# A change to a kernel

A Trainium2 kernel in raw Bass. Each change is traced through the code before it is run; then its result is given, and at the end why.

## The inputs

From the reference program:

~~~python
D_MODEL = 1024
BATCH = 1
SEQ = 1024
DEPTH = 2
A_HEADS = 4
A_QK_DIM = 64
A_V_DIM = 2 * A_QK_DIM
A_QK_COLS = A_HEADS * 2 * A_QK_DIM
A_WIDTH = A_HEADS * A_V_DIM
ROPE_THETA = 500000.0
ROPE_DIM = A_QK_DIM // 4
Q_BLOCK = 128
NEG_INF = -1e30
C_WIDTH = 512
CONV_WIDTH = 3
R_HEADS = 4
R_QK_DIM = 64
R_V_DIM = 2 * R_QK_DIM
R_QK_COLS = R_HEADS * R_QK_DIM
R_WIDTH = R_HEADS * R_V_DIM
R_CHUNK = 128
RET_THETA = 10000.0
N_BRANCH = 3
BRANCH_WIDTH = 512
EPS = 1e-6
SPLIT_SIZES = (A_QK_COLS, A_QK_COLS, A_WIDTH, A_WIDTH,
               C_WIDTH, C_WIDTH, C_WIDTH, C_WIDTH,
               R_QK_COLS, R_QK_COLS, R_WIDTH, R_WIDTH,
               N_BRANCH * D_MODEL)
IN_COLS = sum(SPLIT_SIZES)
D_MIX = D_MODEL
CONV_WIDTH_2 = D_MIX // 4
CONV_GROUPS = 4
CONV_K = 31
MLA_HEADS = 8
MLA_NOPE = 64
MLA_ROPE = 32
MLA_QK = MLA_NOPE + MLA_ROPE
MLA_V = 64
MLA_WIDTH = MLA_HEADS * MLA_V
Q_LORA = 768
KV_LORA = 256
ROPE_THETA_2 = 10000.0
SG_HEADS = 4
SG_CHUNK = 128
def setup_inputs(seed=0):
    out = dict(first_inputs(seed))
    for name, value in second_inputs(seed + 1).items():
        if name != "x":
            out[name + "_2"] = value
    return out
def setup_inputs(seed=0):
    import zlib
    import numpy as np
    out = dict(_drawn_inputs(seed))
    spreads = {}
    factors = {'attn_subln_g': 8.0,
     'final_norm_g': 3.452,
     'conv_b_2': 4.823,
     'conv_ln_g_2': 35.232,
     'conv_ln_b_2': 64.0,
     'conv_pw_b_2': 45.36,
     'q_norm_g_2': 4.593,
     'qk_q_g_2': 5.279,
     'qk_k_g_2': 4.459,
     'sg_ln_g_2': 64.0,
     'sg_ln_b_2': 200.0,
     'sg_b_2': 6.468,
     'branch_norm_g_2': 5.282}
    for name, (base, spread) in spreads.items():
        noise = np.random.default_rng([zlib.crc32(name.encode()), seed]).standard_normal(out[name].shape)
        drawn = base * np.exp(spread * noise) if base else spread * noise
        out[name] = __import__('jax').numpy.asarray(drawn.astype(out[name].dtype))
    for name, factor in factors.items():
        out[name] = (out[name] * factor).astype(out[name].dtype)
    return out
~~~

## The kernel

This version passes the check below. Parts that the changes do not touch are left out, as marked.

~~~python
from contextlib import ExitStack
import numpy as np
import concourse.bass as bass
from concourse import mybir
F32 = mybir.dt.float32
F32R = mybir.dt.float32r
BF16 = mybir.dt.bfloat16
ALU = mybir.AluOpType
ACT = mybir.ActivationFunctionType
AX_X = mybir.AxisListType.X
class Group:
    pass
P = 128
SEQ, D_MODEL, DEPTH = 1024, 1024, 2
KT = D_MODEL // P
NT = SEQ // P
HALF = SEQ // 2
EPS = 1e-6
NEG = -1e30
HEADS = 4
A_QK = 64
B1_TILES = 4
R_CHUNK = 128
M_HEADS, M_NOPE, M_ROPE, M_V = 8, 64, 32, 64
M_QK = M_NOPE + M_ROPE
# ... lines 26 to 39 stand in the diff
B2_PRELUDE = [("q", 0, 0, 0), ("kv", 0, 0, 0), ("st", 0, 0, 0), ("ks", 0, 0, 0), ("q", 0, 1, 0), ("vt", 0, 0, 0),
              ("kv", 0, 1, 0), ("st", 0, 1, 0), ("ks", 0, 1, 0), ("q", 0, 0, 1), ("vt", 0, 1, 0), ("kv", 0, 0, 1),
              ("st", 0, 0, 1)]
B2_STEPS = [([], [("ks", 0, 0, 1)]),
# ... lines 44 to 92 left out
    for kind, h, half in all_pieces(B1_PRELUDE, B1_SLOTS, HEADS):
        if (kind in ("q", "k", "v", "z") or kind in EARLY) and half == 0:
# ... lines 95 to 124 left out
    for kind, p, sd, half in all_pair_pieces():
        if kind in ("q", "kv"):
# ... lines 127 to 141 left out
def uses_of_block1():
    a = [("s", h, q, c) for h in range(HEADS) for q in range(NT) for c in (0, 1)]
    t = []
    a += [x[0] for x in merge_panels(0)]
    a += conv_panels()
# ... lines 147 to 155 stand in the diff
    a = []
    for c in (0, 1):
# ... lines 158 to 183 left out
class Ring:
    def __init__(self, name, uses, sem, buffers=2):
# ... lines 186 to 188 left out
        self.filled_sem = sem(f"{name}_filled")
        self.drained_sem = [sem(f"{name}{b}_drained") for b in range(buffers)]
    def buf(self, use):
        return self.at[use] % self.buffers
    def filled(self, L, use, j=0):
        return self.filled_sem, L * self.n + self.at[use] + 1 + 2 * j
    def drained(self, L, use, j=0):
        u = self.at[use]
        return self.drained_sem[u % self.buffers], L * self.per[u % self.buffers] + u // self.buffers + 1 + j
    def before(self, use):
        return self.at[use] >= self.buffers
    def room(self, L, use, j=0):
        u = self.at[use]
        return self.drained_sem[u % self.buffers], L * self.per[u % self.buffers] + u // self.buffers + j
    def freed(self, use):
        return self.drained_sem[self.at[use] % self.buffers]
# ... lines 205 to 207 left out
class Tally:
    def __init__(self, sem, per_layer, before=0):
        self.sem, self.per, self.before = sem, per_layer, before
    def upto(self, L, k):
        return self.sem, L * self.per + k + self.before
class Chain:
    def __init__(self, sem, base=0):
        self.sem, self.k = sem, base
    def step(self, eng, ins):
        ins.then_inc(self.sem, 1)
        self.k += 1
        eng.wait_ge(self.sem, self.k)
# ... lines 220 to 247 left out
class K:
# ... lines 249 to 263 stand in the diff
            return top.enter_context(nc.semaphore(name))
        def sb(name, shape, dt=F32):
            return top.enter_context(nc.sbuf_tensor(name, shape, dt))
        X = sb("X", [P, KT, SEQ])
        Hhi = sb("Hhi", [P, KT, SEQ], F32R)
# ... lines 269 to 276 left out
        rope = sb("rope", [P, 2, SEQ])
# ... lines 278 to 281 left out
        psA = top.enter_context(nc.psum_tensor("psA", [P, 2, SEQ], F32))
        psT = top.enter_context(nc.psum_tensor("psT", [P, 2, SEQ], F32))
        env = Group()
        env.nc, env.x, env.par1, env.lamv, env.finalg, env.ng = nc, x, par1, lamv, finalg, ng
        env.par2, env.pww, env.sgw, env.sgb, env.consts = par2, pww, sgw, sgb, consts
        env.ropes, env.out, env.xs, env.X, env.Hhi, env.Hlo = ropes, out, xs, X, Hhi, Hlo
        env.Whi, env.Wlo, env.ident, env.ones, env.identb = Whi, Wlo, ident, ones, identb
        env.maskb, env.rope, env.epsc, env.psA, env.psT, env.sem, env.gg = maskb, rope, epsc, psA, psT, sem, gg
# ... lines 290 to 292 left out
        env.out_filled, env.x_ready = Tally(sem("out_filled"), 2 * KT), Tally(sem("x_ready"), 2 * KT)
        env.saved = [Tally(sem(f"saved{half}"), 16) for half in (0, 1)]
        env.sq_done, env.sq_added = Tally(sem("sq_done"), 2 * KT), Tally(sem("sq_added"), 2 * (KT - 1))
        env.summed, env.rstd = Tally(sem("summed"), 2), Tally(sem("rstd"), 2)
        env.h_scaled, env.h_hi, env.h_lo = (Tally(sem(n), 2 * KT) for n in ("h_scaled", "h_hi", "h_lo"))
        env.par2_in = sem("par2_in")
# ... lines 299 to 316 left out
        def _(pool):
# ... lines 318 to 320 left out
            for w_dram, panels, the_runs, base in parts:
                NP = len(panels)
                with pool.Fori(0, DEPTH) as L:
                    for p0, pairs, sizes, off in the_runs:
                        with pool.Fori(0, pairs) as i:
                            for b in (0, 1):
# ... lines 327 to 331 left out
                                pool.wait_ge(s.w_hi, L * NP + p0 + b + 1 + base + i * 2)
# ... lines 333 to 348 left out
def three_pass_half(pe, dst, whi, wlo, rhi, rlo, nk, M, half, begun, arrived=None):
# ... lines 350 to 361 left out
def three_pass(pe, ps, whi, wlo, rhi, rlo, nk, M, begun, first=True, last=True, arrived=None,
               order=None, tile_read=None):
    dst = halves(ps, M)
    order = order or range(nk)
    for k in order:
# ... lines 367 to 369 left out
        for w, r, end in ((whi, rhi, False), (whi, rlo, False), (wlo, rhi, True)):
            for h in (0, 1):
                mm = pe.matmul(dst[h], w[:, cols], r[k][:, h * HALF:(h + 1) * HALF],
                               start=first and k == order[0] and r is rhi and w is whi,
# ... lines 374 to 376 left out
                    begun = None
# ... lines 378 to 383 stand in the diff
def cols(half):
# ... lines 385 to 387 left out
def first_block(env):
    nc, X, Hhi, Hlo, rope, ident, ones = env.nc, env.X, env.Hhi, env.Hlo, env.rope, env.ident, env.ones
    psA, psT, identb, maskb, epsc = env.psA, env.psT, env.identb, env.maskb, env.epsc
    SCALE = A_QK ** -0.5
    with ExitStack() as ctx:
        def sem(name):
            return env.sem("b1_" + name)
        def sb(name, shape, dt=F32):
            return ctx.enter_context(nc.sbuf_tensor("b1_" + name, shape, dt))
        Bhi = sb("Bhi", [P, B1_TILES, SEQ], F32R)
        Blo = sb("Blo", [P, B1_TILES, SEQ], F32R)
        wk = sb("wk", [P, 8, SEQ])
        upad = sb("upad", [P, SEQ + 2])
        rraw = sb("rraw", [P, 2, SEQ])
        par = sb("par", [P, DEPTH, C1.n])
        cur = sb("cur", [P, C1.n])
        fing = sb("fing", [P, KT])
        lamraw = sb("lamraw", [P, DEPTH, 4 * A_QK])
# ... lines 406 to 413 stand in the diff
        rowsum = sb("rowsum", [P, 2, 2])
        inv = sb("inv", [P, 2, 2])
        tok = sb("tok", [P, 2, NT])
        first = sb("first", [P, SEQ])
        a_uses, t_uses = uses_of_block1()
        A = Ring("b1A", a_uses, env.sem)
        T = Ring("b1T", t_uses, env.sem)
        av, f = uses_of_attention(B1_PRELUDE, B1_SLOTS, HEADS)
        AV = Ring("b1AV", av, env.sem, 1)
        F = Ring("b1F", f, env.sem, 3)
# ... lines 424 to 427 left out
        NP = len(P1)
# ... lines 429 to 435 stand in the diff
            sem(n) for n in ("tok_rs", "y_ready", "y_turned", "x_turned", "x_copied"))
# ... lines 437 to 441 left out
        rotated = Tally(sem("rotated"), 4 * HEADS)
# ... lines 443 to 448 left out
        rk_scaled, r_rot = Tally(sem("rk_scaled"), HEADS // 2), Tally(sem("r_rot"), HEADS)
# ... lines 450 to 452 left out
        AQ, AK, AVAL, Z = [wk[:, 0], wk[:, 4]], [wk[:, 1], wk[:, 5]], [wk[:, 2], wk[:, 6]], wk[:, 3]
        RAW = wk[:, 7]
        HELD = {("cx", 0): wk[:, 0], ("cb", 0): wk[:, 1], ("cx", 1): wk[:, 2], ("cb", 1): wk[:, 7]}
        CX, CB = ([HELD.get((n, c), wk[:, t]) for c in range(B1_TILES)] for n, t in (("cx", 4), ("cb", 5)))
        CZ, CONV = wk[:, 6], wk[:, 3]
        GATES = (4, 0)
        WT = X[:, 0:4].rearrange("p a b -> p (a b)").rearrange("p (k q) -> p k q", k=NT)
        PR = [[X[:, 4], X[:, 5]], [X[:, 6], X[:, 7]]]
        TMP, ROT = upad[:, 2:2 + HALF], upad[:, 2 + HALF:]
        XT = [first[:], upad[:, 2:]] + [wk[:, t] for t in range(2, NT)]
        Y, JUNK = [rtab[:, 0:D_MODEL], rraw[:, 0]], psT[:, 1]
        GAIN, MASK = rraw[:, 1], lamt[:]
        SQSUM, SQSUM2, BACK = wk[:, 7], upad[:, 2:], [wk[:, 3 + n // 2, cols(n % 2)] for n in range(KT)]
        OUT, RSTD, ROOT2 = [psA[:, b, 0:HALF] for b in (0, 1)], psT[:, 1, HALF:], psT[:, 1, 0:HALF]
        SQ, SQ2, MEAN2, ROOT1 = (psT[:, 1, 0:HALF], psT[:, 0, 0:HALF]), psT[:, 0, HALF:], rraw[:, 0, 0:HALF], rraw[:, 0, HALF:]
        def scaled_tile(L, half, t):
# ... lines 469 to 476 stand in the diff
        ZE = rtab[:, K.zeta - K.dmask:K.decay - K.dmask].rearrange("p (h c) -> p h c", h=2)
        DEC = rtab[:, K.decay - K.dmask:]
# ... lines 479 to 486 left out
        def rotations(h, kind, half):
            done = [("q", 0), ("k", 0), ("q", 1), ("k", 1)] if h == 0 else [("q", 0), ("q", 1), ("k", 0), ("k", 1)]
            return 4 * h + done.index((kind, half)) + 1
        def head_rows(h):
            return slice((h % 2) * A_QK, (h % 2 + 1) * A_QK)
        def ring_of(use):
            return (A, psA) if use in A.at else (T, psT)
        def load_inputs(sp):
            sp.dma_start(ident[:], env.consts[:, K.ident:K.ident + P]).then_inc(consts_in, 16)
            for t in range(4):
# ... lines 497 to 503 stand in the diff
            if half:
# ... lines 505 to 515 left out
        env.last_sums = last_sums
        def tensor(pe):
            def panel(L, name, rhi, rlo, nk=KT, j=0, arrived=None):
                p = PAN1[name]
                pe.wait_ge(s.w_split, L * NP + p + 3 + j * 2)
                if A.before(name):
                    pe.wait_ge(*A.room(L, name, j))
                three_pass(pe, psA[:, A.buf(name)], env.Whi[:, p % 2], env.Wlo[:, p % 2],
                           [rhi[:, k] for k in range(nk)], [rlo[:, k] for k in range(nk)], nk, P, s.panel_begun)\
                    .then_inc(A.filled_sem, 1)
            def full(dst, lhsT, rhs, start=True, stop=True):
                for h in (0, 1):
                    c = slice(h * HALF, (h + 1) * HALF)
                    mm = pe.matmul(dst[:, c], lhsT, rhs[:, c], start=start, stop=stop)
                return mm
            def turn(dst, src, blocks):
# ... lines 532 to 542 stand in the diff
                    use = ("s", h, q, c)
                    if A.before(use):
                        pe.wait_ge(*A.room(L, use))
                if q == 0:
                    pe.wait_ge(*rotated.upto(L, 4 * h + 4))
# ... lines 548 to 553 left out
                for c in (0, 1):
                    dst = psA[:, A.buf(("s", h, q, c))]
                    pe.matmul(dst[:, q * P:n], identb[:], maskb[:], start=False, stop=True)\
                        .then_inc(A.filled_sem, 1)
            def piece(L, use):
# ... lines 559 to 564 left out
                kind, h, half = use
                c, psF = slice(half * HALF, (half + 1) * HALF), bank(use)
# ... lines 567 to 574 stand in the diff
                    pe.wait_ge(*F.room(L, use))
                if kind in ("q", "k", "v", "z") or kind in EARLY:
                    mm = three_pass_half(pe, psF, env.Whi[:, p % 2], env.Wlo[:, p % 2],
# ... lines 578 to 585 stand in the diff
                    pe.wait_ge(*a_sq.upto(L, 2 * h + half + 1))
                    mm = pe.matmul(psF, ones[:], TMP, start=True, stop=True)
                mm.then_inc(F.filled_sem, 1)
            def values(L, h, g):
                for use in F.last_of(("t", h, 4 * g + 3, g), ("vt", h, 1)):
                    pe.wait_ge(*F.drained(L, use))
                if AV.before((h, g)):
                    pe.wait_ge(*AV.room(L, (h, g)))
# ... lines 594 to 597 left out
                mm.then_inc(AV.filled_sem, 1)
            def attention(L):
                for use in B1_PRELUDE:
                    piece(L, use)
                    if L == 0 and use == ("q", 0, 0):
                        turn_normed((4, 5))
# ... lines 604 to 610 stand in the diff
                    pe.wait_ge(setup, 1)
                scores(L, 0, 0)
                for h in range(HEADS):
                    for q in range(NT):
                        if q + 1 < NT:
                            scores(L, h, q + 1)
# ... lines 617 to 625 left out
                        for use in turns(h, q):
                            k0 = 4 * use[-1]
                            pe.wait_ge(*F.room(L, use))
                            turn(bank(use), PR[q % 2][0][:, k0 * P:], min(4, q + 1 - k0)).then_inc(F.filled_sem, 1)
# ... lines 630 to 639 left out
            def turn_keys(L, pr):
                use = ("ks", pr)
                pe.wait_ge(*rk_scaled.upto(L, pr + 1))
                pe.wait_ge(*T.room(L, use))
                turn(psT[:, T.buf(use)], KZ, NT).then_inc(T.filled_sem, 1)
            def turn_values(L, h):
                use = ("rvt", h)
                pe.wait_ge(*A.drained(L, ("rv", h)))
                pe.wait_ge(*T.room(L, use))
                turn(psT[:, T.buf(use)], R_RAWV, NT).then_inc(T.filled_sem, 1)
            def chunk_scores(L, h):
                use, rows = ("rs", h), head_rows(h)
                ring, ps = ring_of(use)
                pe.wait_ge(*r_rot.upto(L, 2 * (h // 2) + 2))
                pe.wait_ge(*ring.room(L, use))
# ... lines 655 to 657 left out
                mm.then_inc(ring.filled_sem, 1)
            def chunk_states(L, h):
                use, rows = ("kv", h), head_rows(h)
                pe.wait_ge(*T.drained(L, ("rvt", h)))
                if h % 2 == 0:
                    pe.wait_ge(*T.drained(L, ("ks", h // 2)))
                pe.wait_ge(*T.room(L, use))
# ... lines 665 to 668 left out
                mm.then_inc(T.filled_sem, 1)
            def chunk_outputs(L, h):
                use, rows = ("ro", h), head_rows(h)
                ring, ps = ring_of(use)
                pe.wait_ge(*ring.room(L, use))
                pe.wait_ge(*ring_of(("rs", h))[0].drained(L, ("rs", h)))
                pe.wait_ge(*T.drained(L, ("kv", h)))
# ... lines 676 to 680 left out
                mm.then_inc(ring.filled_sem, 1)
            def head_squares(L, h):
                use = ("rss", h)
                pe.wait_ge(*r_sq.upto(L, h + 1))
                pe.wait_ge(*T.room(L, use))
                full(psT[:, T.buf(use)], ones[:], RSQ).then_inc(T.filled_sem, 1)
            def turn_normed(tiles):
                for t in tiles:
# ... lines 689 to 691 left out
                    turn(psA[:, t % 2], Y[t % 2], KT).then_inc(y_turned, 1)
            def turn_tokens(half):
                for t in range(4 * half, 4 * half + 4):
                    if t < 2:
                        pe.wait_ge(*h_lo.upto(0, 14 + 2 * t))
                    else:
                        pe.wait_ge(x_copied, t - 1)
                    turn(psA[:, t % 2], XT[t], KT).then_inc(x_turned, 1)
            pe.wait_ge(consts_in, 48)
            turn_normed(range(4))
            for L in range(DEPTH):
# ... lines 703 to 705 left out
                    panel(L, name, Hhi, Hlo)
                merge(L, 1)
# ... lines 708 to 716 stand in the diff
                chunk_scores(L, 0)
                chunk_states(L, 0)
# ... lines 719 to 722 left out
                panel(L, ("rz", 1), Hhi, Hlo)
                chunk_scores(L, 1)
# ... lines 725 to 735 stand in the diff
                chunk_scores(L, 2)
# ... lines 737 to 772 left out
        def scalar(act):
            def root(L, use, dst, mean, done, cols=SEQ):
                act.wait_ge(*T.filled(L, use))
# ... lines 776 to 778 left out
                act.activation(dst, dst, ACT.Exp, scale=-0.5).then_inc(done, 1)
            def take(L, use, dst, func=ACT.Copy, j=0):
                act.wait_ge(*A.filled(L, use, j))
                act.activation(dst, psA[:, A.buf(use)], func).then_inc(A.freed(use), 1)
            def exps(L, h, q):
                act.wait_ge(*nmax.upto(L, h * NT + q + 1))
                n = (q + 1) * P
                for c in (0, 1):
                    use = ("s", h, q, c)
                    act.activation(PR[q % 2][c][:, 0:n], psA[:, A.buf(use), 0:n], ACT.Exp,
                                   bias=negmax[:, q % 2, c:c + 1], scale=SCALE,
                                   accum_out=rowsum[:, q % 2, c:c + 1]).then_inc(A.freed(use), 1)
# ... lines 791 to 800 stand in the diff
                        act.wait_ge(*a_out.upto(L, 2 * h - 1 + half))
                    act.activation(Z[:, c], psF, ACT.Silu).then_inc(F.freed(use), 1)
                    act.preload_act_table_set("natural_log_exp_and_others")
                elif kind in EARLY:
                    act.wait_ge(*F.filled(L, use))
                    act.activation(HELD[EARLY[kind]][:, c], psF, ACT.Copy).then_inc(F.freed(use), 1)
                elif kind == "ss":
                    n = 2 * h + half
                    act.wait_ge(*F.filled(L, use))
                    act.activation(TMP, psF, ACT.Ln, bias=epsc[:, 0:1], scale=1.0 / P).then_inc(F.freed(use), 1)
                    act.wait_ge(*F.drained(L, use))
                    act.activation(TMP, TMP, ACT.Exp, scale=-0.5).then_inc(a_rs.sem, 1)
            def split(L, h, half):
                c = slice(half * HALF, (half + 1) * HALF)
                act.wait_ge(*a_out.upto(L, 2 * h + half + 1))
                act.activation(Bhi[:, h, c], TMP, ACT.Copy).then_inc(b_hi.sem, 1)
            def values(L, h, g):
                act.wait_ge(*AV.filled(L, (h, g)))
# ... lines 819 to 821 left out
            def attention(L):
                for use in B1_PRELUDE:
                    piece(L, use)
                    if use == ("q", 0, 0):
                        if L == 0:
                            high_tokens(4)
                            high_tokens(5)
                            act.dma_start(par[:], env.par1.rearrange("l p c -> p l c")).then_inc(params_in, 16)
# ... lines 830 to 832 left out
                    elif use == ("k", 0, 0):
                        if L == 0:
                            high_tokens(6)
                            high_tokens(7)
                            copy_tokens(0)
                            act.dma_start(lamraw[:], env.lamv.rearrange("l c -> (l c)").partition_broadcast(P)
                                          .rearrange("p (l c) -> p l c", l=DEPTH)).then_inc(params_in, 16)
                        else:
                            for t in range(4, KT):
                                high(L, 1, t)
# ... lines 843 to 847 left out
                    act.wait_ge(*saved[half].upto(L, 16))
# ... lines 849 to 855 stand in the diff
                for h in range(HEADS):
                    for q in range(NT):
# ... lines 858 to 869 left out
                        for use in turns(h, q):
                            k0, k1 = 4 * use[-1], min(q + 1, 4 * use[-1] + 4)
                            act.wait_ge(*F.filled(L, use))
                            act.activation(WT[:, k0:k1, (q % 4) * P:(q % 4 + 1) * P],
                                           bank(use)[:, 0:(k1 - k0) * P].rearrange("p (k c) -> p k c", c=P),
                                           ACT.Copy).then_inc(F.freed(use), 1)
# ... lines 876 to 886 left out
            def gates(L, i):
                with act.Fori(0, KT // 2) as jj:
                    for b in (0, 1):
                        use = ("gate", i, b)
                        act.wait_ge(*A.drained(L, ("branch", i, 0), jj * 2 + b - 2))
                        act.wait_ge(*A.filled(L, use, jj * 2))
                        act.activation(wk[:, GATES[i] + b], psA[:, A.buf(use)], ACT.Sigmoid)\
                            .then_inc(A.freed(use), 1)
            def keys(L, pr):
                act.wait_ge(*T.filled(L, ("ks", pr)))
                act.activation(KS, psT[:, T.buf(("ks", pr))], ACT.Copy).then_inc(T.freed(("ks", pr)), 1)
# ... lines 898 to 905 left out
                root(L, ("rss", h), RSQ, 1.0 / P, r_rs.sem)
# ... lines 907 to 933 left out
            def high(L, half, t):
                act.wait_ge(*h_scaled.upto(L - 1, half * KT + t + 1))
                act.activation(Hhi[:, t, cols(half)], scaled_tile(L, half, t), ACT.Copy).then_inc(h_hi.sem, 1)
# ... lines 937 to 939 left out
            act.dma_start(GAIN, env.ng.partition_broadcast(P)).then_inc(gain_in, 16)
            for t in range(4, NT):
                act.dma_start(XT[t], x_tiles[t]).then_inc(x_in[t], 16)
# ... lines 943 to 951 left out
            act.dma_start(rope[:], env.ropes[0]).then_inc(rope_in.sem, 16)
            for L in range(DEPTH):
# ... lines 954 to 956 left out
                act.wait_ge(*rotated.upto(L, 4 * HEADS))
                act.dma_start(rope[:], env.ropes[1]).then_inc(rope_in.sem, 16)
                gates(L, 0)
                for c in range(B1_TILES):
# ... lines 961 to 965 left out
                    if c > 1:
                        take(L, ("cb", c), CB[c])
                    take(L, ("cz", c), CZ, ACT.Silu)
                    act.wait_ge(*c_out.upto(L, c + 1))
# ... lines 970 to 986 stand in the diff
                take(L, ("rv", 3), R_RAWV)
                head_norm(L, 2)
                take(L, ("rz", 3), Z, ACT.Silu)
                take(L, ("gate", 2, 0), wk[:, 0], ACT.Sigmoid)
# ... lines 991 to 993 left out
                for j in range(KT):
                    act.wait_ge(*merged.upto(L, KT + j + 1))
                    act.activation(Hhi[:, j], X[:, j], ACT.Copy).then_inc(m_hi.sem, 1)
# ... lines 997 to 999 left out
                if L + 1 < DEPTH:
                    act.dma_start(rope[:], env.ropes[0]).then_inc(rope_in.sem, 16)
# ... lines 1002 to 1026 left out
            act.wait_ge(x_fin, KT)
            act.dma_start(xs_v[:, :, cols(0)], X[:, :, cols(0)]).then_inc(saved[0].sem, 16)
# ... lines 1029 to 1040 stand in the diff
                for c in (0, 1):
                    use = ("s", h, q, c)
                    dve.wait_ge(*A.filled(L, use))
                    step(dve.reduce_max(rowmax[:, c:c + 1], psA[:, A.buf(use), 0:n], AX_X))
                dve.tensor_scalar(negmax[:, q % 2], rowmax[:], -SCALE, None, ALU.mult).then_inc(nmax.sem, 1)
            def mix(L, h, q):
# ... lines 1047 to 1050 left out
                step(dve.reciprocal(inv[:, q % 2], rowsum[:, q % 2]))
                step(dve.tensor_scalar(p1, p1, inv[:, q % 2, 1:2], lam[:, 4:5], ALU.mult, ALU.mult))
                dve.scalar_tensor_tensor(out=p0, in0=p0, scalar=inv[:, q % 2, 0:1], in1=p1, op0=ALU.mult, op1=ALU.add)\
                    .then_inc(mixed.sem, 1)
# ... lines 1055 to 1068 stand in the diff
                elif kind == "ss":
                    n = 2 * h + half
# ... lines 1071 to 1081 left out
            def attention(L):
                for use in B1_PRELUDE:
                    piece(L, use)
                if L == 0:
                    dve.wait_ge(params_in, 32)
# ... lines 1087 to 1093 left out
                for h in range(HEADS):
                    for q in range(NT):
# ... lines 1096 to 1102 left out
                        done, late = late, []
# ... lines 1104 to 1153 left out
            def states(L, h):
                rows = head_rows(h)
                use = ("kv", h)
                kv = psT[:, T.buf(use)]
                dve.wait_ge(*T.filled(L, use))
                step(dve.tensor_copy(ST[rows, P:2 * P], kv[rows, 0:P]))
                for n in range(1, NT - 1):
                    ins = dve.scalar_tensor_tensor(out=ST[rows, (n + 1) * P:(n + 2) * P],
# ... lines 1162 to 1182 left out
            def layer_params(L):
                step(dve.tensor_copy(cur[:], par[:, L]))
                raw = lamraw[:, L].rearrange("p (m two c) -> p m two c", m=2, two=2)
# ... lines 1186 to 1251 left out
            dve.wait_ge(consts_in, 48)
# ... lines 1253 to 1265 left out
            for L in range(DEPTH):
# ... lines 1267 to 1276 left out
                for c in range(B1_TILES):
                    dve.wait_ge(*A.filled(L, ("cc", c)))
# ... lines 1279 to 1294 left out
                    dve.tensor_tensor(Blo[:, c], CONV, Bhi[:, c].bitcast(F32), ALU.subtract)\
# ... lines 1296 to 1304 stand in the diff
                states(L, 0)
                values(L, 1)
# ... lines 1307 to 1315 stand in the diff
                states(L, 2)
# ... lines 1317 to 1351 left out
        env.last_finished = last_finished
        return load_inputs, tensor, scalar, vector
def second_block(env):
    nc, X, Hhi, Hlo, rope, ident, ones = env.nc, env.X, env.Hhi, env.Hlo, env.rope, env.ident, env.ones
    psA, psT, identb, maskb, epsc = env.psA, env.psT, env.identb, env.maskb, env.epsc
    SCALE = M_QK ** -0.5
    with ExitStack() as ctx:
        def sem(name):
            return env.sem("b2_" + name)
        def sb(name, shape, dt=F32):
            return ctx.enter_context(nc.sbuf_tensor("b2_" + name, shape, dt))
        wk = sb("wk", [P, 18, SEQ])
# ... lines 1364 to 1375 left out
        swapm = sb("swapm", [P, 2 * M_ROPE])
        causal = sb("causal", [P, P])
        a_uses, t_uses = uses_of_block2()
        A = Ring("b2A", a_uses, env.sem)
        T = Ring("b2T", t_uses, env.sem)
        av, f = uses_of_pairs()
        AV = Ring("b2AV", av, env.sem, 1)
        F = Ring("b2F", f, env.sem, 3)
# ... lines 1384 to 1428 left out
        Q, PR = [wk[:, 4], wk[:, 5]], [wk[:, 10], wk[:, 11]]
# ... lines 1430 to 1447 left out
        def col(k):
# ... lines 1449 to 1457 left out
        env.norm2 = par[:, 0, C2.norm:C2.norm + KT]
# ... lines 1459 to 1465 left out
        env.load_params2 = load_params
# ... lines 1467 to 1473 left out
        def tensor(pe):
            def panel(L, name, nk=KT, M=P, j=0, tiles=None, dst=None, done=None, first=True, last=True, arrived=None,
# ... lines 1476 to 1478 left out
                if dst is None:
                    if A.before(name):
                        pe.wait_ge(*A.room(L, name, j))
                    dst, done = psA[:, A.buf(name)], A.filled_sem
# ... lines 1483 to 1488 left out
            def full(dst, lhsT, rhs, start=True, stop=True):
                for h in (0, 1):
                    c = slice(h * HALF, (h + 1) * HALF)
                    mm = pe.matmul(dst[:, c], lhsT, rhs[:, c], start=start, stop=stop)
                return mm
# ... lines 1494 to 1516 left out
            def piece(L, use):
# ... lines 1518 to 1521 left out
                c, psF = slice(half * HALF, (half + 1) * HALF), bank(use)
# ... lines 1523 to 1532 left out
                else:
                    source = ("q" if kind == "st" else "kv", p, sd, half)
# ... lines 1535 to 1628 left out
            for L in range(DEPTH):
# ... lines 1630 to 1682 left out
                panel(L, ("kr", 1), KT // 2, P, tiles=range(KT // 2, KT), dst=psT[:, T.buf("kr")],
                      done=T.filled_sem, first=False)
# ... lines 1685 to 1715 left out
        def scalar(act):
# ... lines 1717 to 1723 left out
            def take(L, use, dst, func=ACT.Copy):
                act.wait_ge(*A.filled(L, use))
                act.activation(dst, psA[:, A.buf(use)], func).then_inc(A.freed(use), 1)
# ... lines 1727 to 1729 left out
            def latent(L, j):
# ... lines 1731 to 1733 left out
                first = j in (0, Q_LORA_T)
# ... lines 1735 to 1744 left out
            def piece(L, use):
                kind, p, sd, half = use
                c, psF = slice(half * HALF, (half + 1) * HALF), bank(use)
# ... lines 1748 to 1946 left out
        def vector(dve):
            def step(ins):
                dve_step.step(dve, ins)
# ... lines 1950 to 1966 left out
            def taps(L, t, k0, k1):
# ... lines 1968 to 1971 left out
                for k in range(max(k0, 1), k1):
                    ins = dve.scalar_tensor_tensor(out=YC[:, t], in0=ypad[:, t, k:k + SEQ],
# ... lines 1974 to 1996 left out
            def piece(L, use):
                kind, p, sd, half = use
                c, u, psF = slice(half * HALF, (half + 1) * HALF), half_at(p, sd, half), bank(use)
# ... lines 2000 to 2204 left out
def _tiles(v, n):
    return np.ascontiguousarray(v.reshape(n, P).T)
# ... lines 2207 to 2212 stand in the diff
    out = []
    for name, nk, m in P1:
        if name[0] == "branch":
            w = w_branch[name[1]][:, name[2] * P:(name[2] + 1) * P]
        elif name[0] == "out":
            w = w_out[:, name[1] * P:(name[1] + 1) * P]
# ... lines 2219 to 2224 stand in the diff
    starts = dict(zip(("a", "g", "zc", "cq", "ckv", "kr", "zm", "u", "v", "zs"),
                      np.cumsum([0, 256, 256, 256, 768, 256, 32, 512, 256, 256]).tolist()))
# ... lines 2227 to 2245 left out
    return np.concatenate(out, axis=1)
def _tables():
    f = np.float32
    t = np.zeros((P, K.n), f)
    idx = np.arange(P)
# ... lines 2251 to 2261 stand in the diff
    log_g = np.log(f(1.0) - f(2.0) ** (f(-5.0) - np.arange(HEADS, dtype=f))).astype(f)
    diff = (idx[None, :] - idx[:, None]).astype(f)
    scale = f(A_QK ** -0.5)
# ... lines 2265 to 2274 left out
    inv_a = f(500000.0) ** (-np.arange(0, 16, 2, dtype=f) / f(16))
    inv_r = f(1.0) / (f(10000.0) ** np.linspace(0.0, 1.0, 32, dtype=f))
    inv_m = f(10000.0) ** (-np.arange(16, dtype=f) / f(16))
# ... lines 2278 to 2284 stand in the diff
    ropes[2, M_QK:] = ropes[2, M_NOPE:M_QK, ::-1]
    return t, ropes
def _params1(norm_g, attn_subln_g, conv_w):
    out = np.zeros((DEPTH, P, C1.n), np.float32)
# ... lines 2289 to 2304 left out
        for col, v in ((C2.conv_b, conv_b), (C2.cln_g, cln_g), (C2.cln_b, cln_b), (C2.pwb, pwb),
                       (C2.sln_g, sln_g), (C2.sln_b, sln_b)):
# ... lines 2307 to 2315 left out
def kernel(x, norm_g, w_in, attn_lambda, attn_subln_g, conv_w, w_branch, w_out, final_norm_g, norm_g_2,
# ... lines 2317 to 2323 left out
    consts, ropes = _tables()
# ... lines 2325 to 2349 left out
~~~

## The check

Each version is built for the chip and then run in the instruction-level simulator with its race detector on. The run must end, and the outputs must be finite and agree with the reference within bounds. A version can fail by a data race, a semaphore race, a deadlock, NaN or inf, wrong values, a read of memory that it has not written, or a refusal by the build. The simulator fills memory that was never written with NaN and refuses most reads of bytes that still belong to an earlier tile.

## Change 1, to the kernel above

~~~diff
--- before.py
+++ after.py
@@ -26,14 +26,13 @@
 Q_LORA_T, KV_LORA_T = 6, 2
 CONV_K = 31
 PAD = CONV_K - 1
-B1_PRELUDE = [("q", 0, 0), ("k", 0, 0), ("sq", 0, 0), ("sk", 0, 0), ("q", 0, 1), ("k", 0, 1), ("sq", 0, 1),
-              ("sk", 0, 1), ("v", 0, 0), ("v", 0, 1)]
+B1_PRELUDE = [("q", 0, 0), ("k", 0, 0), ("q", 0, 1), ("k", 0, 1), ("v", 0, 0), ("v", 0, 1)]
 B1_SLOTS = [([("vt", 0, 0)], [("q", 1, 0), ("x0", 0, 0, True)]),
             ([("vt", 0, 1)], [("q", 1, 1), ("x0", 0, 1, True)]),
-            ([("sq", 1, 0)], [("k", 1, 0), ("b0", 0, 0, True), ("ss", -1, 1)]),
-            ([], [("sq", 1, 1), ("k", 1, 1), ("b0", 0, 1, True)]),
-            ([("sk", 1, 0)], [("z", 0, 0)]),
-            ([("sk", 1, 1)], [("z", 0, 1)]),
+            ([], [("k", 1, 0), ("b0", 0, 0, True), ("ss", -1, 1)]),
+            ([], [("k", 1, 1), ("b0", 0, 1, True)]),
+            ([], [("z", 0, 0)]),
+            ([], [("z", 0, 1)]),
             ([("v", 1, 0), ("x1", 0, 0, True)], [("ss", 0, 0), ("x1", 0, 1, True)]),
             ([("b1", 0, 0, True)], [("v", 1, 1), ("b1", 0, 1, True)])]
 EARLY = {"x0": ("cx", 0), "b0": ("cb", 0), "x1": ("cx", 1), "b1": ("cb", 1)}
@@ -147,9 +146,8 @@
     a += [x[0] for x in merge_panels(1)]
     a += [("rq", 0), ("rk", 0), ("rv", 0), ("rz", 0), ("rs", 0), ("rv", 1), ("ro", 0), ("rz", 1), ("rs", 1),
           ("rq", 1), ("ro", 1), ("rk", 1), ("rv", 2), ("rz", 2), ("rs", 2), ("rv", 3), ("ro", 2), ("rz", 3)]
-    t += [("swaprq", 0), ("swaprk", 0), ("ks", 0), ("rvt", 0), ("kv", 0), ("rvt", 1), ("rss", 0), ("kv", 1),
-          ("swaprq", 1), ("rss", 1), ("swaprk", 1), ("ks", 1), ("rvt", 2), ("kv", 2), ("rvt", 3), ("rss", 2),
-          ("rs", 3), ("kv", 3), ("ro", 3), ("rss", 3)]
+    t += [("ks", 0), ("rvt", 0), ("kv", 0), ("rvt", 1), ("rss", 0), ("kv", 1), ("rss", 1), ("ks", 1), ("rvt", 2),
+          ("kv", 2), ("rvt", 3), ("rss", 2), ("rs", 3), ("kv", 3), ("ro", 3), ("rss", 3)]
     a += [x[0] for x in merge_panels(2)]
     return a, t
 def uses_of_block2():
@@ -249,15 +247,13 @@
     ident = 0
     ones = 128
     mask = 256
-    swapa = 384
-    swapr = 512
-    swapm = 640
-    causal = 768
-    dmask = 896
-    xi = 896 + 512
-    zeta = 896 + 768
-    decay = 896 + 1024
-    n = 896 + 1024 + 2
+    swapm = 384
+    causal = 512
+    dmask = 640
+    xi = 640 + 512
+    zeta = 640 + 768
+    decay = 640 + 1024
+    n = 640 + 1024 + 2
 def build(nc, x, w1, par1, lamv, finalg, w2, par2, pww, sgw, sgb, consts, ropes, ng, out, xs):
     with ExitStack() as top:
         def sem(name):
@@ -378,6 +374,8 @@
         if tile_read is not None and k != order[-1]:
             mm.then_inc(tile_read, 1)
     return mm
+def exchange(half):
+    return [i ^ half if i < 2 * half else i for i in range(32)]
 OUTS = [(half, j) for half in (0, 1) for j in range(KT)]
 NORM_AT = {10: (0, 1), 11: (2, 3), 12: (4, 5), 13: (6, 7)}
 NORM_AT2 = {9: (0,), 10: (1,), 11: (2,), 12: (3,), 13: (4,), 14: (5,), 15: (6, 7)}
@@ -406,8 +404,6 @@
         lamt = sb("lamt", [P, 2 * A_QK])
         lam = sb("lam", [P, 6])
         gcol = sb("gcol", [P, 1])
-        swapa = sb("swapa", [P, P])
-        swapr = sb("swapr", [P, P])
         rtab = sb("rtab", [P, K.n - K.dmask])
         rowmax = sb("rowmax", [P, 2])
         negmax = sb("negmax", [P, 2, 2])
@@ -429,7 +425,7 @@
         s, saved = env.s, env.saved
         out_filled, x_ready, sq_done, sq_added = env.out_filled, env.x_ready, env.sq_done, env.sq_added
         summed, rstd, h_scaled, h_hi, h_lo = env.summed, env.rstd, env.h_scaled, env.h_hi, env.h_lo
-        consts_in, params_in, swapa_in, rtab_in = (sem(n) for n in ("consts_in", "params_in", "swapa_in", "rtab_in"))
+        consts_in, params_in, rtab_in = (sem(n) for n in ("consts_in", "params_in", "rtab_in"))
         x_in = [sem(f"x_in{t}") for t in range(NT)]
         gain_in, setup, tok_step = sem("gain_in"), sem("setup"), Chain(sem("tok_step"))
         tok_rs, y_ready, y_turned, x_turned, x_copied = (
@@ -469,8 +465,8 @@
             if L == DEPTH and half:
                 return psT[:, 0, cols(t % 2)]
             return psA[:, t % 2, HALF:]
-        Q, KK, V, R_ROT = wk[:, 0], wk[:, 1], wk[:, 2], wk[:, 7]
-        RSQ, R_RAWQ, R_RAWK, R_RAWV = upad[:, 2:], rraw[:, 0], wk[:, 5], rraw[:, 1]
+        Q, KK, V = wk[:, 0], wk[:, 1], wk[:, 2]
+        RSQ, R_ROT, R_RAWV = upad[:, 2:], rraw[:, 0], rraw[:, 1]
         KZ, SM, KS, ST, QX = wk[:, 4], wk[:, 4], wk[:, 5], wk[:, 6], wk[:, 7]
         DM = rtab[:, 0:HEADS * P].rearrange("p (h c) -> p h c", h=HEADS)
         XI = rtab[:, K.xi - K.dmask:K.zeta - K.dmask].rearrange("p (h c) -> p h c", h=2)
@@ -497,7 +493,6 @@
                 sp.dma_start(XT[t], x_tiles[t]).then_inc(x_in[t], 16)
             for k, dst in ((K.ones, ones[:]), (K.mask, MASK)):
                 sp.dma_start(dst, env.consts[:, k:k + P]).then_inc(consts_in, 16)
-            sp.dma_start(swapa[:], env.consts[:, K.swapa:K.swapa + P]).then_inc(swapa_in, 16)
         env.r_rot, env.x_fin = r_rot, x_fin
         def last_sums(pe, half):
             pe.wait_ge(*sq_added.upto(DEPTH - 1, (KT - 1) * (half + 1)))
@@ -532,11 +527,6 @@
                 for i in range(blocks):
                     mm = pe.transpose(dst[:, i * P:(i + 1) * P], src[:, i * P:(i + 1) * P], ident[:])
                 return mm
-            def swap(L, use, raw, mat, raw_tile):
-                pe.wait_ge(*A.drained(L, raw))
-                if T.before(use):
-                    pe.wait_ge(*T.room(L, use))
-                full(psT[:, T.buf(use)], mat[:], raw_tile).then_inc(T.filled_sem, 1)
             def scores(L, h, q):
                 n = (q + 1) * P
                 for c in (0, 1):
@@ -567,8 +557,8 @@
                 if kind in ("q", "k", "v", "z") or kind in EARLY:
                     p = PAN1[panel_of(kind, h)]
                     pe.wait_ge(s.w_split, L * NP + p + 3)
-                if kind in ("sq", "sk", "vt"):
-                    source = ({"sq": "q", "sk": "k", "vt": "v"}[kind], h, half)
+                if kind == "vt":
+                    source = ("v", h, half)
                     if F.buf(source) != F.buf(use):
                         pe.wait_ge(*F.drained(L, source))
                 if F.before(use):
@@ -578,8 +568,6 @@
                                          [Hhi[:, k] for k in range(KT)], [Hlo[:, k] for k in range(KT)], KT, P,
                                          half, s.panel_begun if half == (kind == "k" and h == 0) else None,
                                          arrived if kind == "q" and h == 0 else None)
-                elif kind in ("sq", "sk"):
-                    mm = pe.matmul(psF, swapa[:], (AQ if kind == "sq" else AK)[h % 2][:, c], start=True, stop=True)
                 elif kind == "vt":
                     mm = turn(psF, RAW[:, c], NT // 2)
                 else:
@@ -604,7 +592,6 @@
                     elif L == 0 and use == ("k", 0, 0):
                         turn_normed((6, 7))
                         turn_tokens(0)
-                        pe.wait_ge(swapa_in, 16)
                     elif L == 0 and use == ("q", 0, 1):
                         turn_tokens(1)
                 if L == 0:
@@ -708,9 +695,6 @@
                 panel(L, ("rq", 0), Hhi, Hlo)
                 panel(L, ("rk", 0), Hhi, Hlo)
                 panel(L, ("rv", 0), Hhi, Hlo)
-                pe.wait_ge(rtab_in, 48)
-                swap(L, ("swaprq", 0), ("rq", 0), swapr, R_RAWQ)
-                swap(L, ("swaprk", 0), ("rk", 0), swapr, R_RAWK)
                 panel(L, ("rz", 0), Hhi, Hlo)
                 turn_keys(L, 0)
                 turn_values(L, 0)
@@ -725,11 +709,9 @@
                 chunk_states(L, 1)
                 panel(L, ("rq", 1), Hhi, Hlo)
                 chunk_outputs(L, 1)
-                swap(L, ("swaprq", 1), ("rq", 1), swapr, R_RAWQ)
                 head_squares(L, 1)
                 panel(L, ("rk", 1), Hhi, Hlo)
                 panel(L, ("rv", 2), Hhi, Hlo)
-                swap(L, ("swaprk", 1), ("rk", 1), swapr, R_RAWK)
                 panel(L, ("rz", 2), Hhi, Hlo)
                 turn_keys(L, 1)
                 turn_values(L, 2)
@@ -791,10 +773,9 @@
             def piece(L, use):
                 kind, h, half = use
                 c, psF = slice(half * HALF, (half + 1) * HALF), bank(use)
-                if kind in ("q", "k", "v"):
+                if kind == "v":
                     act.wait_ge(*F.filled(L, use))
-                    dst = {"q": AQ[h % 2], "k": AK[h % 2], "v": RAW}[kind]
-                    act.activation(dst[:, c], psF, ACT.Copy).then_inc(F.freed(use), 1)
+                    act.activation(RAW[:, c], psF, ACT.Copy).then_inc(F.freed(use), 1)
                 elif kind == "z":
                     act.wait_ge(*F.filled(L, use))
                     if h:
@@ -849,7 +830,6 @@
                 exps(L, 0, 0)
                 if L == 0:
                     act.dma_start(rtab[:], env.consts[:, K.dmask:K.n]).then_inc(rtab_in, 16)
-                    act.dma_start(swapr[:], env.consts[:, K.swapr:K.swapr + P]).then_inc(rtab_in, 16)
                     act.dma_start(fing[:], env.finalg).then_inc(rtab_in, 16)
                     env.load_params2(act)
                 late = []
@@ -970,17 +950,13 @@
                     act.activation(Bhi[:, c], CONV, ACT.Copy).then_inc(b_hi.sem, 1)
                 gates(L, 1)
                 act.wait_ge(*merged.upto(L, KT))
-                take(L, ("rq", 0), R_RAWQ)
-                take(L, ("rk", 0), R_RAWK)
                 take(L, ("rv", 0), R_RAWV)
                 take(L, ("rz", 0), Z, ACT.Silu)
                 keys(L, 0)
                 take(L, ("rv", 1), R_RAWV)
                 head_norm(L, 0)
                 take(L, ("rz", 1), Z, ACT.Silu)
-                take(L, ("rq", 1), R_RAWQ)
                 head_norm(L, 1)
-                take(L, ("rk", 1), R_RAWK)
                 take(L, ("rv", 2), R_RAWV)
                 take(L, ("rz", 2), Z, ACT.Silu)
                 keys(L, 1)
@@ -1029,12 +1005,15 @@
         def vector(dve):
             def step(ins):
                 dve_step.step(dve, ins)
-            def rotate(L, use, raw, raw_tile, dst, done):
-                dve.wait_ge(*A.drained(L, raw))
-                step(dve.tensor_tensor(dst, raw_tile, rope[:, 0], ALU.mult))
-                dve.wait_ge(*T.filled(L, use))
-                dve.tensor_tensor(R_ROT, psT[:, T.buf(use)], rope[:, 1], ALU.mult).then_inc(T.freed(use), 1)
-                dve.wait_ge(*T.drained(L, use))
+            def rotate(L, use, dst, done):
+                raw = psA[:, A.buf(use)]
+                dve.wait_ge(*A.filled(L, use))
+                if use[0] == "rk":
+                    dve.wait_ge(*r_rot.upto(L, 2 * use[1] + 1))
+                step(dve.stream_shuffle(R_ROT, raw, exchange(16)))
+                dve.tensor_tensor(dst, raw, rope[:, 0], ALU.mult).then_inc(A.freed(use), 1)
+                step(dve.tensor_tensor(R_ROT, R_ROT, rope[:, 1], ALU.mult))
+                dve.wait_ge(*A.drained(L, use))
                 dve.tensor_tensor(dst, dst, R_ROT, ALU.add).then_inc(done, 1)
             def maxima(L, h, q):
                 n = (q + 1) * P
@@ -1055,14 +1034,15 @@
             def piece(L, use):
                 kind, h, half = use
                 c, psF = slice(half * HALF, (half + 1) * HALF), bank(use)
-                if kind in ("sq", "sk"):
-                    dst = (AQ if kind == "sq" else AK)[h % 2][:, c]
+                if kind in ("q", "k"):
+                    dst = (AQ if kind == "q" else AK)[h % 2][:, c]
                     dve.wait_ge(*F.filled(L, use))
-                    dve.tensor_tensor(ROT, psF, rope[:, 1, c], ALU.mult).then_inc(F.freed(use), 1)
-                    step(dve.tensor_tensor(dst, dst, rope[:, 0, c], ALU.mult))
+                    step(dve.stream_shuffle(ROT, psF, exchange(8)))
+                    dve.tensor_tensor(dst, psF, rope[:, 0, c], ALU.mult).then_inc(F.freed(use), 1)
+                    step(dve.tensor_tensor(ROT, ROT, rope[:, 1, c], ALU.mult))
                     dve.wait_ge(*F.drained(L, use))
                     dve.tensor_tensor(dst, dst, ROT, ALU.add).then_inc(rotated.sem, 1)
-                    dve.wait_ge(*rotated.upto(L, rotations(h, kind[1], half)))
+                    dve.wait_ge(*rotated.upto(L, rotations(h, kind, half)))
                 elif kind == "vt":
                     dve.wait_ge(*F.filled(L, use))
                     dve.tensor_copy(AVAL[h % 2][:, c], psF).then_inc(F.freed(use), 1)
@@ -1296,9 +1276,9 @@
                         .then_inc(b_lo.sem, 1)
                 merge(L, 1)
                 dve.wait_ge(*rope_in.upto(L, 32))
-                rotate(L, ("swaprq", 0), ("rq", 0), R_RAWQ, Q, r_rot.sem)
-                rotate(L, ("swaprk", 0), ("rk", 0), R_RAWK, KK, r_rot.sem)
-                dve.wait_ge(rtab_in, 48)
+                rotate(L, ("rq", 0), Q, r_rot.sem)
+                rotate(L, ("rk", 0), KK, r_rot.sem)
+                dve.wait_ge(rtab_in, 32)
                 decayed(L, 0)
                 values(L, 0)
                 masked(L, 0)
@@ -1307,9 +1287,9 @@
                 head_tail(L, 0)
                 masked(L, 1)
                 states(L, 1)
-                rotate(L, ("swaprq", 1), ("rq", 1), R_RAWQ, Q, r_rot.sem)
+                rotate(L, ("rq", 1), Q, r_rot.sem)
                 head_tail(L, 1)
-                rotate(L, ("swaprk", 1), ("rk", 1), R_RAWK, KK, r_rot.sem)
+                rotate(L, ("rk", 1), KK, r_rot.sem)
                 decayed(L, 1)
                 values(L, 2)
                 masked(L, 2)
@@ -2207,6 +2187,7 @@
 def _panel(w, nk):
     m = w.shape[1]
     return w.reshape(nk, P, m).transpose(1, 0, 2).reshape(P, nk * m)
+PAIRED = np.r_[0:16, 32:48, 16:32, 48:64]
 def _pack1(w_in, w_branch, w_out):
     starts = dict(zip(("aq", "ak", "av", "az", "cx", "cb", "cc", "cz", "rq", "rk", "rv", "rz", "gate"),
                       np.cumsum([0, 512, 512, 512, 512, 512, 512, 512, 512, 256, 256, 512, 512]).tolist()))
@@ -2219,6 +2200,8 @@
         else:
             c = starts[name[0]] + (name[1] * D_MODEL + name[2] * P if name[0] == "gate" else name[1] * P)
             w = w_in[:, c:c + P]
+            if name[0] in ("rq", "rk"):
+                w = w[:, np.r_[PAIRED, A_QK + PAIRED]]
         out.append(_panel(w, nk))
     return np.concatenate(out, axis=1)
 def _pack2(w_in, w_uq, w_ukv, w_out):
@@ -2251,11 +2234,6 @@
     t[:, K.ident:K.ident + P] = np.eye(P)
     t[:, K.ones:K.ones + P] = 1
     t[:, K.mask:K.mask + P] = np.where(idx[None, :] <= idx[:, None], 0.0, NEG)
-    for col, size, half in ((K.swapa, 64, 8), (K.swapr, 64, 32)):
-        for m in range(P):
-            r = m % size
-            if r < 2 * half:
-                t[m - r + (r + half) % (2 * half), col + m] = 1
     for r in range(M_ROPE):
         t[M_NOPE + (r + 16) % 32, [K.swapm + r, K.swapm + M_ROPE + r]] = 1
     t[:, K.causal:K.causal + P] = idx[:, None] <= idx[None, :]
@@ -2278,7 +2256,7 @@
     for n, inv, half, size, base in ((0, inv_a, 8, 64, 0), (1, inv_r, 32, 64, 0), (2, inv_m, 16, 128, 64)):
         ang = (pos[None, :] * inv[:, None].astype(f)).astype(f)
         for m in range(P):
-            r = (m - base) % size
+            r = PAIRED[m % size] if n == 1 else (m - base) % size
             if m >= base and r < 2 * half:
                 ropes[n, m, 0] = np.cos(ang[r % half])
                 ropes[n, m, 1] = np.sin(ang[r % half]) * (-1 if r < half else 1)
~~~

### Trace

**Step 1. Inventory, in diff order.**
- `B1_PRELUDE` and `B1_SLOTS` lose `sq`/`sk`; F ring positions shift.
- `uses_of_block1` loses four swap uses; the T ring has 16 uses per layer.
- Class `K`: `swapa`/`swapr` go and later columns move down 256.
- `exchange(half)` builds a 32-entry mask.
- The `swapa`, `swapr` tiles and `swapa_in` go.
- `R_ROT` moves from `wk[:, 7]` to `rraw[:, 0]`; `R_RAWQ`/`R_RAWK` go.
- Loads: the swapa DMA goes.
- PE: `swap`, the `sq`/`sk` matmuls, and the `swapa_in` and `rtab_in` waits go.
- ACT: copies of q, k, rq, rk and the swapr DMA go.
- DVE: `rotate` and `piece` read PSUM, shuffle, multiply and add; `rtab_in` 48 becomes 32.
- Host: `PAIRED` permutes rq/rk columns and rope table 1; swap matrices go.

**Step 2. Does the attention shuffle give the old swap?**
`exchange(8)` gives entry 0→8, 7→15, 8→0, 15→7 and 16..31 fixed. The old matrix swapped r and (r+8)%16 for r = m%64 below 16. Rows 0..15 and 64..79 agree, and a self-inverse mask has no direction problem. Rows with m%64 in 32..47 are also exchanged, where the old matrix gave zero. There the result is multiplied by `rope[:, 1]`, which the table loop sets only for `r < 2 * half` = 16. The table's initial fill is left out; a zero sine there makes the product zero.

**Step 3. Does `PAIRED` make the retention pair local?**
Position 0 holds column 0 and position 16 holds column 32; position 32 holds 16 and position 48 holds 48. `exchange(16)` maps 0↔16 and 15↔31 in each 32 rows: 0 with 32, 15 with 47, and in the second block 16 with 48, 31 with 63. Each distance is 32, the old half. The table uses `r = PAIRED[m % size]`, so position 16 has r = 32, angle 0 and sign +; position 0 has sign −. `np.r_[PAIRED, A_QK + PAIRED]` covers both heads of a panel. Queries and keys are permuted alike inside the 64 rows of `head_rows`, so scores, and states whose rows are keys, keep their values.

**Step 4. Is the shuffle legal from PSUM?**
The Vector engine page of the Trainium skill lists `STREAM_SHUFFLE` at 1× for a PSUM operand, and its terms give a 32-way permute. Input and output are fp32. `ROT` is `upad[:, 2 + HALF:]`, 512 columns like `psF`; `R_ROT` is 1024 like `raw`. The following multiply has one PSUM and one SBUF input, the next two SBUF inputs starting at partition 0.

**Step 5. Hazards inside `piece`.**
The order is `step(shuffle)`, the dst multiply incrementing `F.freed`, `step` on ROT in place, the wait on `F.drained`, then the add. ROT is complete before its in-place read; dst is complete by the drained wait. Does the next shuffle overwrite ROT under the add? `dve.wait_ge(*rotated.upto(L, rotations(h, kind, half)))` holds DVE until the add ends. Prelude order q0, k0, q1, k1 gives 1, 2, 3, 4. Head 1 order q0, q1, k0, k1 gives 5 to 8; head 3 ends at 16. All match `rotations`.

**Step 6. Is AQ/AK overwritten while PE reads it?**
Head 2's q reuses `wk[:, 0]`, which head 0's scores read. DVE waits for `F.filled` of that q, a matmul issued after those scores, and the skill states that matmuls complete in program order. Later `x0` on ACT overwrites `wk[:, 0]` for the last head. PE waited for rotated 12 before head 2's scores, and its `x0` fill comes later still.

**Step 7. F ring at the layer's start.**
Positions are now q00 0, k00 1, q01 2, k01 3, v00 4, v01 5. The first three have no room wait. Before, position 2 was `sq`, issued after k00; q01 stands at that point or later, behind its own `arrived` hook. k01 in buffer 0 waits for q00's drain, made by DVE. In layer 0 PE has by then issued both `turn_normed` calls, `turn_tokens(0)` and `turn_tokens(1)`, so DVE's setup does not need k01. `panel_begun` still fires for k at k01, after panel 0's last read in q01.

**Step 8. Could a head's slots deadlock?**
q(1,0) in slot 0, then vt, t and q(1,1): position u+3 needs u drained. DVE reaches q(1,0) in or just after slot 0, and the scores for the next block precede it on PE. Neither wait points to something later on PE. DVE's loop lines are left out, but vt already has DVE in that role.

**Step 9. `rotate` by numbers.**
rq0: `A.filled`, shuffle into `rraw[:, 0]`, Q multiply with `A.freed`, sine multiply, `A.drained`, add with r_rot 1. rk0 waits for r_rot 1 before overwriting R_ROT. rk1 waits for 2·1+1 = 3, which is rq1's add. For rq1, does rk0's add still read R_ROT? PE's `chunk_scores` waits for r_rot 2 and DVE's masked stage needs those scores, so it has ended. Q's write follows the shuffle's step, so merge reads of `wk[:, 0]` have ended. In rq1, the fill follows both `chunk_scores` on PE, the last PE readers of Q for that pair.

**Step 10. T ring.**
New positions: ks0 0, rvt0 1, kv0 2, rvt1 3, rss0 4, kv1 5, rss1 6, ks1 7, rvt2 8. Room for ks0 is 0 in layer 0 and 8 in layer 1, all of that buffer's drains. rss1 now waits for rss0, drained in ACT's first `head_norm`. rvt2 waits for rss1, and ACT runs `head_norm(L, 1)` before taking rv2. ks1 waits for kv1, which `states(L, 1)` drains. No cycle. psT's earlier attention contents were drained before the merges PE has passed.

**Step 11. A ring and removed waits.**
rv0 needs rq0 drained; DVE needs only the fill and rope_in 32, whose DMA ACT issued earlier. rq1 at 9 needs rz1 taken; rk1 at 11 needs rq1, rotated before `head_tail(L, 1)`. On `rtab_in` two DMAs remain, 2·16 = 32, matching DVE's wait. Column `K.n - K.dmask` stays 1026, and `consts_in` stays 48. QX no longer shares `wk[:, 7]` with R_ROT; its next write follows `head_tail(L, 1)`, which needs the outputs that read it. ACT's `keys` writes `wk[:, 5]` only after ks is filled.

**Step 12. Weighing.**
No fault was found. The riskiest new access is the shuffle's reuse of `rraw[:, 0]` between rq and rk, closed by `dve.wait_ge(*r_rot.upto(L, 2 * use[1] + 1))`. What remains open is the unseen table fill and the hidden slot loop. The forecast is a pass.

Verdict before the run: it passes the check (chance of passing: 84 in 100).

### Result

The version failed with a data race.

~~~text
RaceCondition: Single-core race (core 0)
READ(b1_upad) without proper synchronization with prior op WRITE(b1_upad) which is DVE instruction #21, but this READ is only synchronized with DVE instructions through #20.
Prior Instruction I-19786 : DVE StreamShuffle wait:S[b1F_filled]>=1 out=[dt.float32@b1_upad_set+514:[[1026, 128], [1, 512]]] in=[dt.float32@psT_set:[[2048, 128], [1, 512]]] mask=(8, 9, 10, 11, 12, 13, 14, 15, 0, 1, 2, 3, 4, 5, 6, 7, 16, 17, 18, 19, 20, 21, 22, 23, 24, 25, 26, 27, 28, 29, 30, 31)  update:S[b1_dve_step]++1
Current Instruction I-1185 :  PE Matmult out=[dt.float32@psA_set+1536:[[2048, 128], [1, 128]]] in=[dt.float32@ident_set:[[128, 128], [1, 128]], dt.float32@b1_upad_set+514:[[1026, 128], [1, 128]]] start_tensor_calc=True stop_tensor_calc=True is_transpose=True tile_size=(128, 128) tile_position=(0, 0) 
~~~

## Trying a fix

The write, DVE #21, is `stream_shuffle(ROT, psF, exchange(8))` for the first prelude piece: it waits for `b1F_filled` 1 and fills 512 columns of `b1_upad` from offset 514. `ROT` starts at 2 + `HALF` = 514. The read is PE's transpose of the fifth block of `XT[1]`, which is `upad[:, 2:]`, in `turn_tokens(0)` after the k piece. PE is ordered only behind DVE #20. Formerly DVE first wrote `ROT` for `sq`, a fill PE issued after `turn_tokens(0)`; the changed `if kind in ("q", "k"):` starts at the q fill, which precedes it. DVE needs proof that tile 1 is turned: `x_turned` at 2. One wait before the prelude covers all its `ROT` writes; `wk[:, 0]` and `wk[:, 1]` hold no token tile.

~~~diff
--- before.py
+++ after.py
@@ -1061,4 +1061,6 @@
                     .then_inc(b_lo.sem, 1)
             def attention(L):
+                if L == 0:
+                    dve.wait_ge(x_turned, 2)
                 for use in B1_PRELUDE:
                     piece(L, use)
~~~

PE raises `x_turned` in order with the last transpose of each tile, so 2 covers every read of `XT[1]`, and its later increments are ordered after those counted. No cycle should arise: the message shows that the read does not depend on DVE #21, and no F use before `turn_tokens(0)` needs room. The remaining risk is a fault hidden behind this one, in the left-out slot loop, the layer change or the retention rotation. Chance of passing: 82 in 100.

The patched version failed with a data race.

~~~text
PsumBankConflict: PSUM bank conflict (core 0): PE WRITE(psA) and the earlier Activation READ(psA) both use PSUM bank 0, partitions 0-31, and nothing orders them: the earlier instruction is Activation instruction #48 and engine PE is only synchronized with Activation instructions through #47. Two engines may not access one 2048-byte PSUM bank within the same 32-partition quadrant at the same time, reads included and whether or not their bytes overlap (here partitions 0-127 on Activation and 0-127 on PE): the bank is one single-ported RAM per partition and the hardware does not arbitrate. On trn2 the NEFF runs to completion and NRT reports TRAINIUM_NC_ERROR_TYPE_PSUM_COLLISION (NRT_EXEC_COMPLETED_WITH_ERR, code 1004), a colliding read can return corrupted data and a colliding Activation or DVE write is mostly dropped; measured for every pairing of a PE write, an Activation read or write and a DVE read or write in one block, clean across quadrants and across banks. Order the two with a semaphore wait, or put them on different banks. (neuron-cc's scheduler fences such pairs, in a pass co
~~~

### A second try, on top of the first

The first fault is gone; one that it hid now shows. PE writes `psA` bank 0 while ACT #48 still reads it; PE knows ACT only through #47. The message is cut after that. `turn_tokens` uses `psA[:, t % 2]` and waits for `x_copied` at t - 1, so tile 7 proves six copies, tiles 0 to 5. Tile 6 sits in `psA[:, 0]`, and #48 is likely its copy. The next printed `psA` write is `scores(L, 0, 0)`, behind `rotated` 4 and `setup`. Before change 1, ACT copied k01 and `sk` waited for that drain, likely behind ACT's last token copies. Moving `("q", "k")` to DVE cut the tie: `rotated` 4 no longer involves ACT. PE must wait for all eight copies, covering tile 7 too, in layer 0 only.

~~~diff
--- before.py
+++ after.py
@@ -597,4 +597,5 @@
                 if L == 0:
                     pe.wait_ge(setup, 1)
+                    pe.wait_ge(x_copied, NT)
                 scores(L, 0, 0)
                 for h in range(HEADS):
~~~

The wait at `NT` = 8 orders both halves of `psA` behind the copies of tiles 6 and 7, and later uses inherit it. The count rests on one increment per tile, which the waits at t - 1 imply; if the last copies gave none, PE would hang. ACT's copies need only `x_turned`, which PE has issued by then. In layer 1 the q fills need the finished halves of `Hhi`. Further lost orderings through ACT's former q and k copies remain the main risk. Chance of passing: 77 in 100.

The patched version passed the check.

The second run shows the first fault gone, and the third shows no further one; the first wait was run alone and the second only on top of it, and the patched version was not run on a chip. The waits cure both faults. What they give up, in layer 0, is overlap: DVE's first prelude piece with the turning of tiles 0 and 1, and the first scores with the last token copies. The copies of tiles 6 and 7, and one increment for each, were inferred from waits: `copy_tokens` is left out. That the second message's PE write belongs to the first scores was inferred too, since the printed message names neither instruction beyond its engine and ACT #48; the passing run agrees with it. The printed lines show no other place to mend.

## Why change 1 failed

When two engines access the same bytes and at least one of them writes, the later access must be ordered after the earlier one, whatever names the views carry. Before the change the ("sq", 0, 0) fill, `b1F_filled` 3, protected tile 1: PE issued it after `turn_tokens(0)`, and PE's matmuls complete in program order. A chip is exposed too: the skill calls unsynced concurrent access to the same memory a real hazard, and shuffled query values could replace input tokens (not run).

The second fault has a stricter rule: PE may not write a PSUM bank while ACT reads the same bank and quadrant, even at other bytes. The first use of each `A` buffer in layer 0 has no room wait, so some other wait must order it behind the buffer's last reader from startup.

The trace in hindsight. Step 5 asked whether "the next shuffle" could overwrite ROT under the add, and looked only at later users of the name ROT. It never listed the other views of `upad`. Step 4 even quoted `upad[:, 2 + HALF:]`. Step 7 named `turn_tokens(0)` but tested it only for deadlock. The printed `XT = [first[:], upad[:, 2:]]` and the hook under `use == ("k", 0, 0)`, set against DVE's new wait on the q fill, were enough to see the race.

A second place went unvisited, and the second run showed it. Step 11 went through removed waits but did not ask what ACT's q and k drains had ordered on PE besides their own data. The printed `pe.wait_ge(x_copied, t - 1)` stops at six copies, and no printed wait before the first `scores` covers the rest. The patched version adds that wait.

Step 12's "No fault was found" rested on these gaps. Its claim that the riskiest new access is the reuse of `rraw[:, 0]` was false: that access was ROT on `upad`, which its list of open points also left out.

To carry over. When a change makes an engine write a scratch tile at an earlier semaphore value, list every view of the underlying buffer, startup staging included, and check that the write is still ordered after the last earlier access through each of them. When it takes work off an engine, check also which earlier accesses by that engine the removed completions had ordered.
